# A change to a kernel

A Trainium2 kernel in raw Bass. Each change is traced through the code before it is run; then its result is given, and at the end why.

## The inputs

From the reference program:

~~~python
D_MODEL = 1024
BATCH = 1
SEQ = 256
DEPTH = 2
HEAD_DIM = 64
N_ATTN_HEADS = 8
N_KV_GROUPS = 2
GQA_RATIO = N_ATTN_HEADS // N_KV_GROUPS
ATTN_WIDTH = N_ATTN_HEADS * HEAD_DIM
N_MLP_GROUPS = 8
MLP_WIDTH = N_MLP_GROUPS * HEAD_DIM
MIX_WIDTH = ATTN_WIDTH + MLP_WIDTH
KV_WIDTH = N_KV_GROUPS * HEAD_DIM
N_BRANCH = 3
GATE_WIDTH = N_ATTN_HEADS * N_BRANCH
IN_SIZES = [ATTN_WIDTH] + [KV_WIDTH] * 6 + [GATE_WIDTH, MLP_WIDTH, MLP_WIDTH]
IN_WIDTH = ATTN_WIDTH + 6 * KV_WIDTH + GATE_WIDTH + 2 * MLP_WIDTH
ROT_DIM = HEAD_DIM // 4
ROPE_THETA = 500000.0
CMP_LEN = 32
CMP_STRIDE = 16
CMP_HIDDEN = 256
SEL_LEN = 64
N_SELECT = 16
WINDOW = 512
Q_BLOCK = 128
CHUNK = 128
D_FF = 2816
CONV_WIDTH = 3
PLE_DIM = 256
NORM_EPS = 1e-6
NEG = -1e30
FORCED = 1e9
POOL_WIDTH = 512
POOL_WINDOWS = (2, 4, 8, 16)
POOL_GROUPS = len(POOL_WINDOWS)
POOL_GROUP_DIM = POOL_WIDTH // POOL_GROUPS
GLA_HEADS = 4
GLA_DK = 64
GLA_DV = 128
GLA_KEY_WIDTH = GLA_HEADS * GLA_DK
GLA_GATE_RANK = 16
def setup_inputs(seed=0):
    out = dict(first_inputs(seed))
    for name, value in second_inputs(seed + 1).items():
        if name != "x":
            out[name + "_2"] = value
    return out
def setup_inputs(seed=0):
    import zlib
    import numpy as np
    out = dict(_drawn_inputs(seed))
    spreads = {}
    factors = {'gmlp_ln_g': 3.928,
     'gmlp_ln_b': 8.0,
     'ple_norm_g': 5.652,
     'norm_pre_mix_2': 3.129,
     'norm_post_mix_2': 4.731,
     'norm_pre_ffn_2': 3.718,
     'norm_post_ffn_2': 5.557,
     'pool_scale_2': 6.243,
     'b_gla_a_2': 2.696,
     'gla_norm_2': 8.0,
     'mla_q_norm_2': 8.0,
     'mla_kv_norm_2': 8.0}
    for name, (base, spread) in spreads.items():
        noise = np.random.default_rng([zlib.crc32(name.encode()), seed]).standard_normal(out[name].shape)
        drawn = base * np.exp(spread * noise) if base else spread * noise
        out[name] = __import__('jax').numpy.asarray(drawn.astype(out[name].dtype))
    for name, factor in factors.items():
        out[name] = (out[name] * factor).astype(out[name].dtype)
    return out
~~~

## The kernel

This version passes the check below. Parts that the changes do not touch are left out, as marked.

~~~python
import concourse.bass as bass
from concourse import mybir
from contextlib import ExitStack
F32 = mybir.dt.float32
F32R = mybir.dt.float32r
I32 = mybir.dt.int32
ALU = mybir.AluOpType
ACT = mybir.ActivationFunctionType
AX = mybir.AxisListType
P = 128
SEQ, DM, DEPTH = 256, 1024, 2
TT = SEQ // P
EPS = 1e-6
NEG = -1e30
BLK = 512
UNIT = 2048
RING = 3
KC8 = DM // P
HEADS, HD, GROUPS = 8, 64, 2
W1 = 2328
GATE1, U1, V1 = 1280, 1304, 1816
CMP_N, CMP_HID = 15, 256
# ... lines 23 to 25 left out
GQ, GK, GV, GR, GA, CQ, CKV, KR = 512, 768, 1024, 1536, 2048, 2064, 2448, 2704
QK = 96
D_FF = 2816
FB = 256
# ... lines 30 to 37 left out
class Seen:
    def __init__(self):
        self.n = {}
    def __call__(self, sem, k=1):
        self.n[id(sem)] = self.n.get(id(sem), 0) + k
# ... lines 43 to 67 stand in the diff
    for l in range(DEPTH):
        gate_blocks = blocks_of(Z2, W2)
        matrix(A["w_in_2"][l], KC8, blocks_of(0, Z2) + gate_blocks[0:2])
# ... lines 71 to 79 left out
def two_blocks(nc, A, out):
    units, ffn = unit_plan(A)
    ffn_starts = sorted(u for u, _, _ in ffn.values())
    with ExitStack() as ctx:
# ... lines 84 to 90 left out
        xhi = sb("x_hi", [P, KC8, SEQ], F32R)
        xlo = sb("x_lo", [P, KC8, SEQ], F32R)
# ... lines 93 to 96 left out
        normed = sb("normed", [P, TT, DM])
# ... lines 98 to 111 left out
        trig = sb("trig", [P, 256])
        rope2 = sb("rope2", [P, 2, TT, 16])
        ssq = sb("ssq", [P, 8])
        rstd = sb("rstd", [P, 8])
        mix_rstd = sb("mix_rstd", [P, 8])
        half_neg = sb("half_neg", [P, 8])
        stat = sb("stat", [P, TT, 6])
        mean_var = sb("mean_var", [P, TT, 2])
        nmax = sb("nmax", [P, 2, 2])
        esum = sb("esum", [P, TT, HEADS, 3])
# ... lines 122 to 124 left out
        acc_banks = ctx.enter_context(nc.psum_tensor("acc", [P, 2, TT, BLK], F32))
        acc = acc_banks[:].rearrange("p b t n -> p t b n")
        aux = ctx.enter_context(nc.psum_tensor("aux", [P, 4, BLK], F32))
# ... lines 128 to 131 left out
        e_buf = carve(3072, 1024).rearrange("p (b n) -> p b n", b=2)
        pT = carve(4096, 1024).rearrange("p (b n) -> p b n", b=2)
        hid = carve(3072, 512, 2 * CMP_N).rearrange("p (k n) -> p k n", k=2)
        ecT = carve(3072, 2048, CMP_N).rearrange("p (t h q) -> p t h q", t=TT, h=HEADS)
        attn = carve(6144, 1024).rearrange("p (t n) -> p t n", t=TT)
# ... lines 137 to 139 left out
        mlp = carve(9216, 1024).rearrange("p (t n) -> p t n", t=TT)
        x_cmp = carve(10240, 960).rearrange("p (k c g n) -> p k c g n", k=2, c=16, g=GROUPS)
        part = carve(10240, 1024).rearrange("p (a n) -> p a n", a=2)
# ... lines 143 to 145 left out
        factor = carve(11936, 48).rearrange("p (t h b) -> p t h b", t=TT, h=HEADS)
# ... lines 147 to 154 left out
        rope1_cols = z[:, :, W1:W1 + 320]
        rope1 = rope1_cols.rearrange("p t (a u f) -> p t a u f", a=2, u=ROPE_UNITS)
        rope_c = sb("rope_c", [CMP_N, 2, GROUPS, 8])
# ... lines 158 to 187 left out
        masks_in, tables_in, vecs_in, h_in, out_done = (
            sem(s) for s in ("masks_in", "tables_in", "vecs_in", "h_in", "out_done"))
        small1_in, small2_in, post_in = sem("small1_in"), sem("small2_in"), sem("post_in")
        ple_in, pool_in, pos_in = sem("ple_in"), sem("pool_in"), sem("pos_in")
        setup_done = sem("setup_done")
        tile_done, half_done = sem("tile_done"), sem("half_done")
        sumsq_ready, rstd_ready, normed_ready = sem("sumsq_ready"), sem("rstd_ready"), sem("normed_ready")
        tp_ready, xhi_ready, x_split = sem("tp_ready"), sem("xhi_ready"), sem("x_split")
        acc_out, h_ready = sem("acc_out"), sem("h_ready")
        zc2_done = sem("zc2_done")
        rope_done, gelu_done, ct_ready, xc_sum, xc_hi = (
            sem("rope_done"), sem("gelu_done"), sem("ct_ready"), sem("xc_sum"), sem("xc_hi"))
# ... lines 200 to 204 left out
        ln_var = sem("ln_var")
        sc_ready, sc_shift, sc_exp, ec_ready, ect_ready, ect_out = (
            sem(s) for s in ("sc_ready", "sc_shift", "sc_exp", "ec_ready", "ect_ready", "ect_out"))
        cpv_done, cmp_out, gmlp_out, gate_done = sem("cpv_done"), sem("cmp_out"), sem("gmlp_out"), sem("gate_done")
        s_ready, max_ready, e_ready, pt_ready, pts_ready, pts_ready_dve, pv_done, mixed_ready = (
            sem(s) for s in ("s_ready", "max_ready", "e_ready", "pt_ready", "pts_ready", "pts_ready_dve", "pv_done", "mixed_ready"))
# ... lines 211 to 224 left out
        for which, names in (("first", VECS1), ("second", VECS2)):
# ... lines 226 to 229 left out
        def vec(key, i):
            return vecs[:, g_of[key] + i:g_of[key] + i + 1]
# ... lines 232 to 234 left out
        def first_steps():
            steps = []
            for qt in range(TT):
                for hd in range(HEADS):
                    g = hd // (HEADS // GROUPS)
                    lanes = [dict(q=qT[:, hd, qt * P:(qt + 1) * P], k=kT[:, 2 * br + g, :],
                                  v=z[:, :, 896 + 256 * br + g * HD:896 + 256 * br + (g + 1) * HD],
                                  o=aux[:, (1 + br, (3, 0)[br])[qt], hd * HD:(hd + 1) * HD],
                                  sums=esum[:, qt, hd, 1 + br:2 + br]) for br in range(2)]
                    steps.append(dict(qt=qt, nk=(qt + 1) * P, lanes=lanes))
            return steps
        def second_steps():
            steps = []
            for qt in range(TT):
                for h2 in range(0, HEADS, 2):
                    lanes = [dict(q=mqT[:, hd, qt * P:(qt + 1) * P], k=mkT[:, hd, :], v=m_v[:, :, hd, :],
                                  o=aux[:, 1 + qt, hd * HD:(hd + 1) * HD], sums=m_sum[:, qt, hd:hd + 1])
# ... lines 252 to 257 stand in the diff
            return i * 32 + 16 * (unit // RING + 1)
        block = ctx.enter_context(nc.Block())
        @block.sync
        def _(sp):
# ... lines 262 to 291 left out
            sp.wait_ge(h_ready, 5 * DEPTH * TT)
# ... lines 293 to 295 left out
        def _(pool):
# ... lines 297 to 307 stand in the diff
                    pool.tensor_scalar(rstd[:, t:t + 1], ssq[:, t:t + 1], 1.0 / DM, EPS, ALU.mult, ALU.add)
                    pool.drain()
                    pool.tensor_tensor(rstd[:, t:t + 1], rstd[:, t:t + 1], half_neg[:, 0:1], ALU.pow).then_inc(rstd_ready, 1)
            def residual_roots(counts):
                for t in range(TT):
                    pool.wait_ge(sumsq_ready, seen(sumsq_ready, counts[t]))
# ... lines 314 to 318 left out
            def first_small(l):
                pool.dma_start(ws_raw, A["gmlp_ws"][l].rearrange("g t s -> t g s")).then_inc(small1_in, 16)
                for i, name in enumerate(("gmlp_ln_g", "gmlp_ln_b")):
                    pool.dma_start(ln_gb[:, i], A[name][l].partition_broadcast(P)).then_inc(small1_in, 16)
                pool.dma_start(cmp_w2, A["cmp_w2"][l].rearrange("k (c p) d -> p k c d", p=P)).then_inc(small1_in, 16)
                for kv in range(2):
                    for g in range(GROUPS):
                        pool.dma_start(cmp_b2[:, kv, g], A["cmp_b2"][l, kv].partition_broadcast(CMP_N)).then_inc(small1_in, 16)
                pool.dma_start(p_in, A["p"][l].rearrange("(t p) n -> p t n", p=P)).then_inc(small1_in, 16)
# ... lines 328 to 350 stand in the diff
                inverse_root(TT, DM, 2)
            for l in range(DEPTH):
                inverse_root(TT, DM, 2)
                pool.wait_ge(h_ready, (3 * DEPTH + 2 * l) * TT)
                post_gains(A["norm_post_mix_2"][l], A["norm_post_ffn_2"][l])
                pool.dma_start(b_gla, A["b_gla_a_2"][l].partition_broadcast(P)).then_inc(small2_in, 16)
                pool.dma_start(w_a2, A["w_gla_a2_2"][l]).then_inc(small2_in, 16)
                pool.dma_start(pool_mat, A["c_pool"]).then_inc(pool_in, 16)
                pool.dma_start(w_pool, A["w_pool_2"][l].rearrange("g c d -> c g d")).then_inc(pool_in, 16)
                pool.wait_ge(sumsq_ready, seen(sumsq_ready, 2 * TT))
                pool.tensor_scalar(mix_rstd[:, 0:2], ssq[:, 0:2], 1.0 / 384, EPS, ALU.mult, ALU.add)
# ... lines 362 to 368 stand in the diff
        @block.scalar
        def _(act):
            seen = Seen()
            st = {"split": 0, "unit": 0}
            def split(u):
                s = u % RING
                kc, n = (KC8, FB) if units[u] is None else units[u][1:]
# ... lines 376 to 379 left out
            def split_ahead(more=2):
                top = min(st["unit"] + more, len(units) - 1)
                for f in ffn_starts:
                    if st["split"] <= f + 2:
                        top = min(top, f + 1)
                while st["split"] <= top:
                    split(st["split"])
                    st["split"] += 1
            def sums_of_squares(src, width, at=0, junk=0):
# ... lines 389 to 398 stand in the diff
                    else:
                        for j in range(m):
                            last = act.activation(xhi[:, at + k + j, :], bank[:, j], ACT.Copy, scale=gain(k + j))
                    last.then_inc(xhi_ready, 1)
            def next_block(n_units=2):
                st["unit"] += n_units
                split_ahead(1)
                act.wait_ge(unit_done, st["unit"])
            def scaled_out(i, n, dst, func):
                if i == 0:
                    act.wait_ge(rstd_ready, seen(rstd_ready))
                for t in range(TT):
                    last = act.activation(dst(t), acc[:, t, i % 2, 0:n], func, scale=rstd[:, t:t + 1])
                last.then_inc(acc_out, 1)
            def residual_sum(t, b):
                act.drain()
                act.activation(aux[:, 2 + b], acc[:, t, b], ACT.Square,
                               accum_out=ssq[:, 2 * b + t:2 * b + t + 1]).then_inc(sumsq_ready, 1)
# ... lines 417 to 424 left out
            def ffn_steps(which, l):
# ... lines 426 to 455 left out
                hidden(FSTEPS - 1, (FSTEPS - 1) % 2)
# ... lines 457 to 462 stand in the diff
                    else:
                        act.wait_ge(unit_done, st["unit"])
# ... lines 465 to 471 stand in the diff
                        nk = steps[i]["nk"]
                        act.wait_ge(max_ready, b_max + i + 1)
                        if i >= 2:
                            act.wait_ge(pt_ready, b_pt + i - 1)
                        for a, lane in enumerate(steps[i]["lanes"]):
                            last = act.activation(e[:, i % 2, a * 256:a * 256 + nk], acc[:, 0, i % 2, a * 256:a * 256 + nk],
                                                  ACT.Exp, bias=nmax[:, i % 2, a:a + 1], accum_out=lane["sums"])
                        last.then_inc(e_ready, 1)
                    j = i - 1
                    if j >= 0 and j % 2 == 0:
                        nk = steps[j]["nk"]
                        act.wait_ge(pt_ready, b_pt + j + 1)
# ... lines 484 to 489 stand in the diff
            act.dma_start(vecs[:], A["vecs"]).then_inc(vecs_in, 16)
            act.wait_ge(h_in, 16)
            act.wait_ge(vecs_in, 16)
            for l in range(DEPTH):
                key = lambda name: ("first", l, name)
                if l:
                    act.wait_ge(h_ready, seen(h_ready, TT))
                split_ahead(0)
# ... lines 498 to 506 stand in the diff
                    last = act.activation(zc2[:, t], z[:, t, 512:768].rearrange("p (u d) -> p u d", u=4).unsqueeze(2)
                                          .broadcast_to([P, 4, 2, HD]), ACT.Copy)
                last.then_inc(zc2_done, 1)
# ... lines 510 to 517 stand in the diff
                for i in range(6):
                    act.wait_ge(qk_ready, seen(qk_ready))
                    t, which = i % 2, i // 2
# ... lines 521 to 527 stand in the diff
                act.wait_ge(hidT_ready, seen(hidT_ready))
                for kv in range(2):
                    for c2 in range(2):
                        last = act.activation(hT[:, kv, c2], acc[:, 1, kv, c2 * 30:(c2 + 1) * 30], ACT.Gelu_apprx_tanh,
# ... lines 532 to 538 stand in the diff
                act.activation(ec, ec, ACT.Exp).then_inc(sc_exp, 1)
                act.wait_ge(ect_ready, seen(ect_ready))
                for qt in range(TT):
# ... lines 542 to 553 stand in the diff
                st["unit"] += 2
# ... lines 555 to 678 left out
        def _(dve):
            seen = Seen()
            st = {"split": 0, "unit": 0}
            def split(u):
                s = u % RING
                kc, n = (KC8, FB) if units[u] is None else units[u][1:]
# ... lines 685 to 687 left out
            def split_ahead(more=2):
                top = min(st["unit"] + more, len(units) - 1)
                for f in ffn_starts:
                    if st["split"] <= f + 2:
                        top = min(top, f + 1)
                while st["split"] <= top:
                    split(st["split"])
                    st["split"] += 1
            def normalize(src, width, at=0, to=0):
# ... lines 697 to 706 stand in the diff
                        last = dve.tensor_tensor(xlo[:, at + k:at + k + m, :], bank[:, 0:m], hi, ALU.subtract)
                    else:
                        for j in range(m):
                            last = dve.scalar_tensor_tensor(xlo[:, at + k + j, :], bank[:, j], gain(k + j), hi[:, j],
                                                            ALU.mult, ALU.subtract)
                    last.then_inc(x_split, 1)
            def gained(i, t, b):
                cols = slice(b * BLK, (b + 1) * BLK)
# ... lines 715 to 728 left out
            def ffn_steps(which, l):
# ... lines 730 to 768 left out
                if which == "first":
# ... lines 770 to 776 stand in the diff
                        nk, qt = steps[i]["nk"], steps[i]["qt"]
                        dve.wait_ge(s_ready, b_s + i + 1)
                        lanes = lanes_of(acc[:, 0, i % 2])
                        dve.tensor_tensor(lanes[:, :, qt * P:nk], lanes[:, :, qt * P:nk],
                                          causal.unsqueeze(1).broadcast_to([P, 2, P]), ALU.add)
                        dve.drain()
                        dve.tensor_reduce(nmax[:, i % 2], lanes[:, :, 0:nk], AX.X, ALU.max, negate=True).then_inc(max_ready, 1)
                    j = i - 1
                    if j >= 0 and j % 2 == 1:
                        nk = steps[j]["nk"]
                        dve.wait_ge(pt_ready, b_pt + j + 1)
# ... lines 788 to 796 stand in the diff
                dve.tensor_tensor(b, x2, sin, ALU.mult)
# ... lines 798 to 833 left out
            for l in range(DEPTH):
                key = lambda name: ("first", l, name)
                seen(sumsq_ready, TT), seen(rstd_ready)
                split_ahead(0)
                x_low(KC8, lambda k: vec(key("pre_mix_g"), k))
# ... lines 839 to 855 stand in the diff
                    for odd in range(2):
                        rows = slice(odd * HD, (odd + 1) * HD)
                        for g in range(GROUPS):
                            src = aux[rows, kv, g * SEQ:(g + 1) * SEQ].rearrange("p (m c i) -> p i c m", c=8, i=2)[:, odd]
# ... lines 860 to 865 left out
                for kv in range(2):
                    dve.wait_ge(xc_hi, seen(xc_hi))
                    dve.tensor_tensor(x_cmp_split(xlo_flat, kv), x_cmp[:, kv].rearrange("p c g n -> p (c g n)"),
                                      x_cmp_split(xhi_flat, kv).bitcast(F32), ALU.subtract).then_inc(xc_split, 1)
# ... lines 870 to 873 left out
                for a in range(2):
# ... lines 875 to 893 stand in the diff
                dve.tensor_tensor(v, v, ln_gb[:, 1].unsqueeze(1).broadcast_to([P, TT, 512]), ALU.add).then_inc(ln_done, 1)
# ... lines 895 to 897 left out
                dve.tensor_tensor(kcv, aux[0:CMP_N, 2, 0:256].rearrange("p (k g d) -> p k g d", k=2, g=GROUPS), cmp_b2, ALU.add)
                dve.drain()
# ... lines 900 to 906 stand in the diff
                        aux[:, g // 4, (g % 4) * P:(g % 4 + 1) * P].rearrange("p (t d) -> p t d", t=TT),
                        vec(key("gmlp_bs"), g), z[:, :, U1 + g * HD:U1 + (g + 1) * HD], ALU.add, ALU.mult)
                last.then_inc(gmlp_out, 1)
# ... lines 910 to 916 left out
                dve.tensor_tensor(ec, ec, cmax[:].unsqueeze(3).broadcast_to([P, TT, HEADS, CMP_N]), ALU.subtract).then_inc(sc_shift, 1)
                dve.wait_ge(sc_exp, seen(sc_exp))
                for t in range(TT):
                    dve.tensor_tensor(ec[:, t], ec[:, t], cmp_mask[:, 1, t].unsqueeze(1).broadcast_to([P, HEADS, CMP_N]), ALU.mult)
                dve.drain()
# ... lines 922 to 963 stand in the diff
# ... lines 964 to 980 left out
                for nb in range(2):
                    st["unit"] += 2
# ... lines 983 to 988 stand in the diff
                    else:
                        dve.wait_ge(unit_done, st["unit"])
                    cols = slice(nb * BLK, (nb + 1) * BLK)
                    dve.tensor_tensor(normed[:, :, cols], acc[:, :, nb, :], ple_gate[:, :, cols], ALU.mult).then_inc(acc_out, 1)
                    dve.drain()
                    dve.tensor_tensor(h[:, :, cols], h[:, :, cols], normed[:, :, cols], ALU.add).then_inc(h_ready, 1)
                seen(acc_out, 2 * 2 + 2 + 2)
                split_ahead()
            for l in range(DEPTH):
                key = lambda name: ("second", l, name)
                def gated(nb, b, first):
# ... lines 1000 to 1002 left out
                    cols = slice(nb * BLK, (nb + 1) * BLK)
# ... lines 1004 to 1096 left out
                dve.wait_ge(acc_out, seen(acc_out, 4 + 2 + 2))
# ... lines 1098 to 1100 left out
                dve.tensor_copy(kf[:, :, :, 64:96], kr.unsqueeze(2).broadcast_to([P, TT, HEADS, 32])).then_inc(mrope_done, 1)
                for nb in range(2):
                    gated(nb, 1, False)
# ... lines 1104 to 1109 stand in the diff
                    last = dve.tensor_tensor(normed[:, t, 512:1024].rearrange("p (h d) -> p h d", d=HD),
                                             aux[:, 1 + t].rearrange("p (h d) -> p h d", d=HD),
                                             m_sum[:, t].unsqueeze(2).broadcast_to([P, HEADS, HD]), ALU.mult)
                last.then_inc(normed_ready, 1)
# ... lines 1114 to 1139 left out
        def _(pe):
            seen = Seen()
            st = {"unit": 0}
            out_n = {"n": 0}
            def weights(u):
                return whi[:, u % RING], wlo[:, u % RING]
            def three(o, xs, ws, start, stop, **kw):
                (xh, xl), (wh, wl) = xs, ws
# ... lines 1148 to 1154 stand in the diff
                    if i >= 2:
                        pe.wait_ge(acc_out, base + i - 1)
                    nks = sum(kc for kc, n in unit_cols)
                    k = 0
                    for kc, n in unit_cols:
                        u = st["unit"]
                        pe.wait_ge(lo_ready, u + 1)
                        wh, wl = weights(u)
                        apart = tiles_apart and i == len(blocks) - 1 and k + kc == nks
                        order = ([(c, t) for t in range(TT) for c in range(kc)] if apart
                                 else [(c, t) for c in range(kc) for t in range(TT)])
                        for c, t in order:
                            if i == 0 and pairs and (k + c) % 2 == 0 and t == 0:
                                pe.wait_ge(pairs, seen(pairs))
                            rows = slice(t * P, (t + 1) * P)
                            last = three(acc[:, t, (i + bank) % 2, 0:n], (x[0][:, k + c, rows], x[1][:, k + c, rows]),
                                         (wh[:, c * n:(c + 1) * n], wl[:, c * n:(c + 1) * n]),
                                         k + c == 0, k + c == nks - 1, skip_group_check=True)
                            if apart and (c, t) == (kc - 1, 0):
                                last.then_inc(tile_done, 1)
# ... lines 1175 to 1180 stand in the diff
                u = st["unit"]
                pe.wait_ge(lo_ready, u + 1)
                wh, wl = weights(u)
                if pairs:
                    pe.wait_ge(pairs, seen(pairs))
                for nb in range(2):
                    for c in range(2):
                        cols = slice(c * DM + nb * BLK, c * DM + (nb + 1) * BLK)
# ... lines 1189 to 1192 left out
                    if blocks_apart and nb == 0:
                        last.then_inc(half_done, 1)
# ... lines 1195 to 1201 stand in the diff
                        pe.wait_ge(x_split, n - 1)
# ... lines 1203 to 1209 stand in the diff
            turned = {"n": 0}
            def full(nblocks, nunits_kc=4):
                return [[(4, BLK), (4, BLK)] for _ in range(nblocks)]
            def ffn_steps(which, l):
                u0 = ffn[which, l][0]
                fs0 = seen.now(f_split)
                pe.wait_ge(acc_out, out_n["n"])
                def up(j_unit, u, par):
                    for part in range(2):
                        pe.wait_ge(lo_ready, j_unit + (part + 1))
                        wh, wl = weights(u + part)
                        for c2 in range(2):
                            for k in range(KC8):
                                cols = slice(k * FB + c2 * P, k * FB + (c2 + 1) * P)
# ... lines 1224 to 1262 left out
            def attention(steps, e, pt):
                b_e, b_pts, b_dve = seen.now(e_ready), seen.now(pts_ready), seen.now(pts_ready_dve)
                n = len(steps)
                for i in range(n + 2):
# ... lines 1267 to 1275 left out
                    if 0 <= j < n:
                        pe.wait_ge(e_ready, b_e + j + 1)
                        for a in range(2):
                            for kt in range(steps[j]["nk"] // P):
                                c0 = a * 256 + kt * P
# ... lines 1281 to 1283 left out
                    if 0 <= j < n:
# ... lines 1285 to 1293 left out
                        last.then_inc(pv_done, 1)
# ... lines 1295 to 1297 left out
            for l in range(DEPTH):
                if l:
                    pe.wait_ge(h_ready, 3 * TT * l)
# ... lines 1301 to 1308 stand in the diff
                        for t in range(TT):
                            last = pe.transpose(aux[:, kv, g * SEQ + t * P:g * SEQ + (t + 1) * P],
# ... lines 1311 to 1313 left out
                for i in range(6):
# ... lines 1315 to 1317 left out
                    for j in range(4):
# ... lines 1319 to 1324 stand in the diff
                        u = st["unit"]
# ... lines 1326 to 1328 left out
                        for c in range(8):
                            cols = slice(c * CMP_HID, (c + 1) * CMP_HID)
# ... lines 1331 to 1365 left out
                for t in range(TT):
                    for hd in range(HEADS):
                        c0 = (t * HEADS + hd) * CMP_N
# ... lines 1369 to 1381 left out
                last.then_inc(cpv_done, 1)
# ... lines 1383 to 1391 stand in the diff
                pe.wait_ge(h_ready, (3 * l + 2) * TT)
                turn(h, KC8)
# ... lines 1394 to 1551 left out
    A = {}
# ... lines 1553 to 1555 left out
        A[name] = nc.dram_tensor("in_" + name, a.shape, mybir.dt.from_np(a.dtype), kind="ExternalInput").ap()
# ... lines 1557 to 1560 left out
~~~

## The check

Each version is built for the chip and then run in the instruction-level simulator with its race detector on. The run must end, and the outputs must be finite and agree with the reference within bounds. A version can fail by a data race, a semaphore race, a deadlock, NaN or inf, wrong values, a read of memory that it has not written, or a refusal by the build. The simulator fills memory that was never written with NaN and refuses most reads of bytes that still belong to an earlier tile.

## Change 1, to the kernel above

~~~diff
--- before.py
+++ after.py
@@ -43,25 +43,26 @@
         return self.n[id(sem)]
     def now(self, sem):
         return self.n.get(id(sem), 0)
+W1_BLOCKS = ((V1, W1 - V1), (0, BLK), (BLK, BLK), (2 * BLK, U1 - 2 * BLK), (U1, V1 - U1))
 def blocks_of(lo, hi):
     return [(a, min(BLK, hi - a)) for a in range(lo, hi, BLK)]
 def unit_plan(A):
     units, ffn = [], {}
     def cols(w, k0, k1, c0, n):
         return (w[k0 * P:k1 * P, c0:c0 + n].rearrange("(k p) n -> p k n", p=P), k1 - k0, n)
-    def matrix(w, nk, blocks):
+    def matrix(w, nk, blocks, k_starts=(0, 4)):
         for c0, n in blocks:
-            for k0 in range(0, nk, 4):
+            for k0 in [k for k in k_starts if k < nk]:
                 units.append(cols(w, k0, min(k0 + 4, nk), c0, n))
     def ffn_units(key, up, down):
         ffn[key] = (len(units), up, down)
         units.extend([None] * FUNITS)
     for l in range(DEPTH):
-        matrix(A["w_in"][l], KC8, blocks_of(0, W1))
+        matrix(A["w_in"][l], KC8, W1_BLOCKS)
         for kv in range(2):
             for half in range(2):
                 units.append(cols(A["cmp_w1"][l, kv], half * 8, half * 8 + 8, 0, CMP_HID))
-        matrix(A["w_o"][l], KC8, blocks_of(0, DM))
+        matrix(A["w_o"][l], KC8, blocks_of(0, DM), k_starts=(4, 0))
         ffn_units(("first", l), A["w_up"][l], A["w_down"][l])
         matrix(A["w_ple_gate"][l], KC8, blocks_of(0, DM))
         units.append(cols(A["w_ple_proj"][l], 0, 2, 0, DM))
@@ -252,6 +253,10 @@
                              for hd in (h2, h2 + 1)]
                     steps.append(dict(qt=qt, nk=(qt + 1) * P, lanes=lanes))
             return steps
+        def aux_banks(n):
+            return aux[:, n % 2, :]
+        def acc_second(n):
+            return acc[:, n % 2, 1, :]
         def lanes_of(bank):
             return bank.rearrange("p (a n) -> p a n", a=2)
         def arrival(i, unit):
@@ -297,11 +302,12 @@
             seen = Seen()
             pool.memset(half_neg[:], -0.5).then_inc(setup_done, 1)
             pool.memset(zero_row[:], 0.0).then_inc(setup_done, 1)
-            def inverse_root(n, width, k, dst=rstd):
+            def inverse_root(n, width, k, at=0, dst=rstd):
                 pool.wait_ge(sumsq_ready, seen(sumsq_ready, n))
-                pool.tensor_scalar(dst[:, 0:k], ssq[:, 0:k], 1.0 / width, EPS, ALU.mult, ALU.add)
+                cols = slice(at, at + k)
+                pool.tensor_scalar(dst[:, cols], ssq[:, cols], 1.0 / width, EPS, ALU.mult, ALU.add)
                 pool.drain()
-                pool.tensor_tensor(dst[:, 0:k], dst[:, 0:k], half_neg[:, 0:k], ALU.pow).then_inc(rstd_ready, 1)
+                pool.tensor_tensor(dst[:, cols], dst[:, cols], half_neg[:, cols], ALU.pow).then_inc(rstd_ready, 1)
             def tile_roots():
                 for t in range(TT):
                     pool.wait_ge(sumsq_ready, seen(sumsq_ready))
@@ -328,23 +334,24 @@
             def post_gains(a, b):
                 pool.dma_start(post_g[:, 0], a.partition_broadcast(P)).then_inc(post_in, 16)
                 pool.dma_start(post_g[:, 1], b.partition_broadcast(P)).then_inc(post_in, 16)
+            pool.dma_start(rope1_cols, A["c_rope1"]).then_inc(tables_in, 16)
+            pool.dma_start(rope_c[:], A["c_rope_c"]).then_inc(tables_in, 16)
+            pool.dma_start(trig[:, 0:2].bitcast(I32), A["positions_2"]).then_inc(pos_in, 16)
+            pool.dma_start(trig[:, 2:18], A["c_inv_freq"].partition_broadcast(P)).then_inc(pos_in, 16)
             pool.wait_ge(setup_done, 2)
             for l in range(DEPTH):
                 inverse_root(TT, DM, 2)
-                if l:
-                    pool.wait_ge(h_ready, 3 * TT * l)
-                else:
-                    pool.dma_start(rope1_cols, A["c_rope1"]).then_inc(tables_in, 16)
-                    pool.dma_start(rope_c[:], A["c_rope_c"]).then_inc(tables_in, 16)
-                    pool.dma_start(trig[:, 0:2].bitcast(I32), A["positions_2"]).then_inc(pos_in, 16)
-                    pool.dma_start(trig[:, 2:18], A["c_inv_freq"].partition_broadcast(P)).then_inc(pos_in, 16)
-                first_small(l)
-                post_gains(A["post_mix_g"][l], A["post_ffn_g"][l])
                 pool.wait_ge(ln_var, seen(ln_var))
                 pool.tensor_scalar(rstd[:, 4:6], mean_var[:, :, 1], 1.0, EPS, ALU.mult, ALU.add)
                 pool.drain()
                 pool.tensor_tensor(rstd[:, 4:6], rstd[:, 4:6], half_neg[:, 0:2], ALU.pow).then_inc(rstd_ready, 1)
-                inverse_root(2 * TT, 512, 4)
+                if l:
+                    pool.wait_ge(h_ready, 3 * TT * l)
+                first_small(l)
+                post_gains(A["post_mix_g"][l], A["post_ffn_g"][l])
+                inverse_root(TT, 512, 2, 2)
+                inverse_root(1, 512, 1, 0)
+                inverse_root(1, 512, 1, 1)
                 residual_roots((3, 1))
                 tile_roots()
                 residual_roots((2, 2))
@@ -362,7 +369,7 @@
                 pool.tensor_scalar(mix_rstd[:, 2:4], ssq[:, 2:4], 1.0 / 256, EPS, ALU.mult, ALU.add)
                 pool.drain()
                 pool.tensor_tensor(mix_rstd[:, 0:4], mix_rstd[:, 0:4], half_neg[:, 0:4], ALU.pow).then_inc(rstd_ready, 1)
-                inverse_root(1, 128, 8, mix_rstd)
+                inverse_root(1, 128, 8, dst=mix_rstd)
                 residual_roots((3, 1))
                 tile_roots()
                 residual_roots((2, 2))
@@ -389,10 +396,10 @@
                 for t in range(TT):
                     act.activation(normed[:, t, junk:junk + width], src(t), ACT.Square,
                                    accum_out=ssq[:, at + t:at + t + 1]).then_inc(sumsq_ready, 1)
-            def x_high(nk, gain, at=0, xhi=xhi):
+            def x_high(nk, gain, at=0, xhi=xhi, banks=aux_banks):
                 for k in range(0, nk, 2):
                     act.wait_ge(tp_ready, seen(tp_ready))
-                    bank = aux[:, (seen.now(tp_ready) - 1) % 2, :].rearrange("p (k s) -> p k s", k=2)
+                    bank = banks(seen.now(tp_ready) - 1).rearrange("p (k s) -> p k s", k=2)
                     m = min(2, nk - k)
                     if gain is None:
                         last = act.activation(xhi[:, at + k:at + k + m, :], bank[:, 0:m], ACT.Copy)
@@ -457,6 +464,7 @@
                 for sm in (gu_ready, hc_conv, fa_ready):
                     seen(sm, FSTEPS) if which == "first" or sm is not hc_conv else None
                 st["unit"] = u0 + FUNITS
+                split_ahead(1)
                 for t in range(TT):
                     if t == 0:
                         act.wait_ge(tile_done, seen(tile_done))
@@ -465,7 +473,7 @@
                     for b in range(2):
                         residual_sum(t, b)
                 seen(rstd_ready, TT)
-            def attention(steps, e, pt):
+            def attention(steps, e, pt, between={}):
                 b_max, b_pt, b_pv = seen.now(max_ready), seen.now(pt_ready), seen.now(pv_done)
                 for i in range(len(steps) + 1):
                     if i < len(steps):
@@ -484,6 +492,8 @@
                         if j >= 2:
                             act.wait_ge(pv_done, b_pv + j - 1)
                         act.activation(pt(j % 2)[:, :, 0:nk], lanes_of(acc[:, 1, j % 2])[:, :, 0:nk], ACT.Copy).then_inc(pts_ready, 1)
+                    if i in between:
+                        between[i]()
                 for sm in (max_ready, pt_ready, pv_done):
                     seen(sm, len(steps))
             act.dma_start(masks[:], A["c_masks"]).then_inc(masks_in, 16)
@@ -498,9 +508,10 @@
                 x_high(KC8, lambda k: vec(key("pre_mix_g"), k))
                 sums_of_squares(lambda t: h[:, t], DM)
                 split_ahead()
-                for i, (c0, n) in enumerate(blocks_of(0, W1)):
+                for i, (c0, n) in enumerate(W1_BLOCKS[:-1]):
                     next_block()
-                    scaled_out(i, n, lambda t: z[:, t, c0:c0 + n], ACT.Copy)
+                    scaled_out(i, n, lambda t: z[:, t, c0:c0 + n], ACT.Copy if i else ACT.Gelu_apprx_tanh)
+                seen(rstd_ready)
                 split_ahead()
                 act.drain()
                 for t in range(TT):
@@ -510,8 +521,9 @@
                 if l == 0:
                     act.wait_ge(ang_ready, 1)
                     act.activation(rope2[:].rearrange("p a t f -> p (a t f)"), trig[:, 128:192], ACT.Sin).then_inc(trig_done, 1)
+                next_block()
+                scaled_out(len(W1_BLOCKS) - 1, BLK, lambda t: z[:, t, U1:V1], ACT.Gelu_apprx_tanh)
                 act.activation(z[:, :, GATE1:U1], z[:, :, GATE1:U1], ACT.Tanh, scale=0.5).then_inc(gate_done, 1)
-                act.activation(z[:, :, V1:W1], z[:, :, V1:W1], ACT.Gelu_apprx_tanh).then_inc(gelu_done, 1)
                 for kv in range(2):
                     act.wait_ge(xc_sum, seen(xc_sum))
                     act.activation(x_cmp_split(xhi_flat, kv), x_cmp[:, kv].rearrange("p c g n -> p (c g n)"), ACT.Copy).then_inc(xc_hi, 1)
@@ -521,7 +533,6 @@
                     src = aux[0:HD, 2 + i % 2, :].rearrange("p (h s) -> p h s", h=4)
                     dst = kT[:, :, t * P:(t + 1) * P] if which == 2 else qT[:, which * 4:which * 4 + 4, t * P:(t + 1) * P]
                     act.activation(dst, src, ACT.Copy, scale=1.0 if which == 2 else HD ** -0.5).then_inc(qk_out, 1)
-                act.activation(z[:, :, U1:V1], z[:, :, U1:V1], ACT.Gelu_apprx_tanh).then_inc(gelu_done, 1)
                 for kv in range(2):
                     next_block()
                     act.activation(hid[:, kv], acc[0:2 * CMP_N, 0, kv, 0:CMP_HID], ACT.Copy).then_inc(hid_out, 1)
@@ -532,7 +543,6 @@
                                               bias=vec(key("cmp_b1"), kv * 2 + c2))
                 last.then_inc(hT_out, 1)
                 act.wait_ge(kcT_ready, seen(kcT_ready))
-                seen(rstd_ready)
                 act.activation(kcT, aux[0:HD, 3, 0:30].rearrange("p (g n) -> p g n", g=2), ACT.Copy).then_inc(kcT_out, 1)
                 split_ahead()
                 act.wait_ge(sc_shift, seen(sc_shift))
@@ -542,12 +552,17 @@
                     last = act.activation(ecT[:, qt].rearrange("p (a h) q -> p a (h q)", a=2),
                                           acc[0:CMP_N, qt], ACT.Copy)
                 last.then_inc(ect_out, 1)
-                attention(first_steps(), e_buf, lambda b: lanes_of(pT[:, b]))
-                act.wait_ge(mixed_ready, seen(mixed_ready))
-                sums_of_squares(lambda t: attn[:, t], 512)
+                act.wait_ge(gmlp_out, seen(gmlp_out))
                 sums_of_squares(lambda t: mlp[:, t], 512, at=2, junk=512)
-                seen(rstd_ready)
-                x_high(KC8, lambda k: vec(key("attn_out_g"), k) if k < 4 else vec(key("mlp_out_g"), k - 4))
+                def attention_sum(t):
+                    act.wait_ge(mixed_ready, seen(mixed_ready))
+                    act.activation(normed[:, t, 0:512], attn[:, t], ACT.Square,
+                                   accum_out=ssq[:, t:t + 1]).then_inc(sumsq_ready, 1)
+                attention(first_steps(), e_buf, lambda b: lanes_of(pT[:, b]), {HEADS + 4: lambda: attention_sum(0)})
+                x_high(4, lambda k: vec(key("mlp_out_g"), k), banks=acc_second)
+                attention_sum(1)
+                seen(rstd_ready, 3)
+                x_high(4, lambda k: vec(key("attn_out_g"), k), at=4)
                 next_block()
                 for t in range(TT):
                     residual_sum(t, 0)
@@ -697,10 +712,10 @@
                 for t in range(TT):
                     last = dve.tensor_scalar(normed[:, t, to:to + width], src(t), rstd[:, at + t:at + t + 1], None, ALU.mult)
                 return last
-            def x_low(nk, gain, at=0, xhi=xhi, xlo=xlo):
+            def x_low(nk, gain, at=0, xhi=xhi, xlo=xlo, banks=aux_banks):
                 for k in range(0, nk, 2):
                     dve.wait_ge(xhi_ready, seen(xhi_ready))
-                    bank = aux[:, (seen.now(xhi_ready) - 1) % 2, :].rearrange("p (k s) -> p k s", k=2)
+                    bank = banks(seen.now(xhi_ready) - 1).rearrange("p (k s) -> p k s", k=2)
                     m = min(2, nk - k)
                     hi = xhi[:, at + k:at + k + m, :].bitcast(F32)
                     if gain is None:
@@ -770,7 +785,8 @@
                     seen(hc_ready, 4 * FSTEPS)
                 seen(sg_ready, FSTEPS), seen(fhi_ready, FSTEPS)
                 st["unit"] = u0 + FUNITS
-            def attention(steps, pt, after=None):
+                split_ahead(1)
+            def attention(steps, pt, between={}):
                 b_s, b_pt, b_pv = seen.now(s_ready), seen.now(pt_ready), seen.now(pv_done)
                 for i in range(len(steps) + 1):
                     if i < len(steps):
@@ -788,9 +804,10 @@
                         if j >= 2:
                             dve.wait_ge(pv_done, b_pv + j - 1)
                         dve.tensor_copy(pt(j % 2)[:, :, 0:nk], lanes_of(acc[:, 1, j % 2])[:, :, 0:nk]).then_inc(pts_ready_dve, 1)
+                    if i in between:
+                        between[i]()
                 for sm in (s_ready, pt_ready, pv_done):
                     seen(sm, len(steps))
-                dve.wait_ge(pv_done, seen.now(pv_done))
             def rotate(x1, x2, cos, sin, temps):
                 a, b, c, d = temps
                 dve.tensor_tensor(a, x1, cos, ALU.mult)
@@ -839,17 +856,32 @@
                 if l == 0:
                     split_ahead(1)
                     angles()
-                for nb in range(5):
+                for i in range(4):
                     st["unit"] += 2
                     split_ahead(1)
+                    if i == 1:
+                        dve.wait_ge(acc_out, seen(acc_out))
+                        for t in range(TT):
+                            dve.bn_stats(stat[:, t], z[:, t, V1:W1])
+                        dve.drain()
+                        for t in range(TT):
+                            last = dve.bn_aggr(mean_var[:, t], stat[:, t])
+                        last.then_inc(ln_var, 1)
+                    elif i == 2:
+                        dve.wait_ge(rstd_ready, seen(rstd_ready))
+                        for t in range(TT):
+                            dve.tensor_scalar(z[:, t, V1:W1], z[:, t, V1:W1], mean_var[:, t, 0:1], rstd[:, 4 + t:5 + t],
+                                              ALU.subtract, ALU.mult)
                 split_ahead()
                 dve.wait_ge(tables_in, 32)
-                dve.wait_ge(acc_out, seen(acc_out, 5))
+                dve.wait_ge(acc_out, seen(acc_out, 3))
                 dve.wait_ge(zc2_done, seen(zc2_done))
                 heads = z[:, :, 0:ROPE_UNITS * HD].rearrange("p t (u d) -> p t u d", d=HD)
                 for t in range(TT):
                     rotate(heads[:, t, :, 0:8], heads[:, t, :, 8:16], rope1[:, t, 0], rope1[:, t, 1],
                            [rt[:, a, t] for a in range(4)]).then_inc(rope_done, 1)
+                st["unit"] += 2
+                split_ahead(1)
                 pe0 = g_of["first", l, "cmp_pe"]
                 for kv in range(2):
                     dve.wait_ge(ct_ready, seen(ct_ready))
@@ -875,19 +907,6 @@
                     last = dve.tensor_tensor(wsT[:, a * 4:a * 4 + 4], aux[:, a, :].rearrange("p (g s) -> p g s", g=4),
                                              keep_le.unsqueeze(1).broadcast_to([P, 4, P]), ALU.mult)
                 last.then_inc(ws_out, 1)
-                dve.wait_ge(small1_in, 16 * 9 * (l + 1))
-                dve.wait_ge(gelu_done, seen(gelu_done))
-                for t in range(TT):
-                    dve.bn_stats(stat[:, t], z[:, t, V1:W1])
-                dve.drain()
-                for t in range(TT):
-                    last = dve.bn_aggr(mean_var[:, t], stat[:, t])
-                last.then_inc(ln_var, 1)
-                dve.wait_ge(rstd_ready, seen(rstd_ready))
-                for t in range(TT):
-                    dve.tensor_scalar(z[:, t, V1:W1], z[:, t, V1:W1], mean_var[:, t, 0:1], rstd[:, 4 + t:5 + t],
-                                      ALU.subtract, ALU.mult)
-                dve.drain()
                 v = z[:, :, V1:W1]
                 dve.tensor_tensor(v, v, ln_gb[:, 0].unsqueeze(1).broadcast_to([P, TT, 512]), ALU.mult)
                 dve.drain()
@@ -900,7 +919,7 @@
                 rotate(kcv[:, 0, :, 0:8], kcv[:, 0, :, 8:16], rope_c[:, 0], rope_c[:, 1],
                        [rt_c[:, a] for a in range(4)]).then_inc(kcv_out, 1)
                 dve.wait_ge(mix_ready, seen(mix_ready))
-                dve.wait_ge(gelu_done, seen(gelu_done))
+                dve.wait_ge(acc_out, seen(acc_out))
                 for g in range(8):
                     last = dve.scalar_tensor_tensor(
                         mlp[:, :, g * HD:(g + 1) * HD],
@@ -922,42 +941,47 @@
                 dve.tensor_reduce(esum[:, :, :, 0], ec, AX.X, ALU.add).then_inc(ec_ready, 1)
                 dve.drain()
                 gate = z[:, :, GATE1:U1].rearrange("p t (h b) -> p t h b", b=3)
-                def gate_factor(b0, b1):
-                    s, f = esum[:, :, :, b0:b1], factor[:, :, :, b0:b1]
+                def gate_factor(b0, b1, t):
+                    s, f = esum[:, t, :, b0:b1], factor[:, t, :, b0:b1]
                     dve.tensor_scalar(s, s, 1e-30, None, ALU.max)
                     dve.drain()
                     dve.reciprocal(f, s)
                     dve.drain()
-                    dve.tensor_tensor(f, f, gate[:, :, :, b0:b1], ALU.mult)
+                    dve.tensor_tensor(f, f, gate[:, t, :, b0:b1], ALU.mult)
                     dve.drain()
                 def heads_of(ap):
                     return ap.rearrange("p (h d) -> p h d", d=HD)
                 def factor_of(t, b):
                     return factor[:, t, :, b:b + 1].broadcast_to([P, HEADS, HD])
-                gate_factor(0, 1)
+                for t in range(TT):
+                    gate_factor(0, 1, t)
                 dve.wait_ge(cpv_done, seen(cpv_done))
                 for t in range(TT):
                     last = dve.tensor_tensor(heads_of(attn[:, t]), heads_of(aux[:, 3 - t]), factor_of(t, 0), ALU.mult)
                 last.then_inc(cmp_out, 1)
-                attention(first_steps(), lambda b: lanes_of(pT[:, b]))
-                gate_factor(1, 3)
-                for t in range(TT):
+                normalize(lambda t: mlp[:, t], 512, at=2, to=512)
+                def branches(t):
+                    dve.wait_ge(pv_done, pv0 + (t + 1) * HEADS)
+                    gate_factor(1, 3, t)
                     for b in range(2):
                         o = heads_of(aux[:, (1 + b, (3, 0)[b])[t]])
                         dve.tensor_tensor(heads_of(part[:, b]), o, factor_of(t, 1 + b), ALU.mult)
                     dve.drain()
                     dve.tensor_tensor(attn[:, t], attn[:, t], part[:, 0], ALU.add)
                     dve.drain()
-                    last = dve.tensor_tensor(attn[:, t], attn[:, t], part[:, 1], ALU.add)
-                    if t == 0:
-                        dve.drain()
-                last.then_inc(mixed_ready, 1)
+                    dve.tensor_tensor(attn[:, t], attn[:, t], part[:, 1], ALU.add).then_inc(mixed_ready, 1)
+                def normalize_attention(t):
+                    dve.wait_ge(rstd_ready, seen(rstd_ready))
+                    dve.tensor_scalar(normed[:, t, 0:512], attn[:, t], rstd[:, t:t + 1], None, ALU.mult).then_inc(normed_ready, 1)
+                pv0 = seen.now(pv_done)
+                attention(first_steps(), lambda b: lanes_of(pT[:, b]),
+                          {HEADS + 2: lambda: branches(0), 2 * HEADS - 1: lambda: normalize_attention(0)})
+                x_low(4, lambda k: vec(key("mlp_out_g"), k), banks=acc_second)
+                branches(1)
                 split_ahead()
                 seen(sumsq_ready, 2 * TT)
-                dve.wait_ge(rstd_ready, seen(rstd_ready))
-                normalize(lambda t: attn[:, t], 512)
-                normalize(lambda t: mlp[:, t], 512, at=2, to=512).then_inc(normed_ready, 1)
-                x_low(KC8, lambda k: vec(key("attn_out_g"), k) if k < 4 else vec(key("mlp_out_g"), k - 4))
+                normalize_attention(1)
+                x_low(4, lambda k: vec(key("attn_out_g"), k), at=4)
                 dve.wait_ge(post_in, 32 * (l + 1))
                 st["unit"] += 2
                 split_ahead(1)
@@ -983,6 +1007,7 @@
                     split_ahead(1)
                 x_low(2, None)
                 st["unit"] += 1
+                split_ahead(1)
                 for nb in range(2):
                     if nb == 0:
                         dve.wait_ge(half_done, seen(half_done))
@@ -1104,6 +1129,7 @@
                 split_ahead()
                 seen(acc_out, 2)
                 attention(second_steps(), lambda b: lanes_of(m_pT[:, b]))
+                dve.wait_ge(pv_done, seen.now(pv_done))
                 dve.reciprocal(m_sum[:], m_sum[:])
                 dve.drain()
                 for t in range(TT):
@@ -1148,7 +1174,7 @@
                 for n, (x, w) in enumerate(((xh, wh), (xh, wl), (xl, wh))):
                     last = pe.matmul(o, x, w, start=start and n == 0, stop=stop and n == 2, **kw)
                 return last
-            def project(blocks, x=(xhi, xlo), bank=0, pairs=None, tiles_apart=False):
+            def project(blocks, x=(xhi, xlo), bank=0, pairs=None, tiles_apart=False, then=None):
                 base = out_n["n"]
                 pe.wait_ge(acc_out, base) if base else None
                 for i, unit_cols in enumerate(blocks):
@@ -1175,6 +1201,8 @@
                         last.then_inc(unit_done, 1)
                         st["unit"] += 1
                         k += kc
+                        if then and k == kc and i == 0:
+                            then()
                 out_n["n"] += len(blocks)
             def two_blocks_unit(at, pairs, x=(xhi, xlo), blocks_apart=False):
                 pe.wait_ge(acc_out, out_n["n"])
@@ -1195,7 +1223,7 @@
                 last.then_inc(unit_done, 1)
                 st["unit"] += 1
                 out_n["n"] += 2
-            def turn(src, nk, at=0):
+            def turn(src, nk, at=0, banks=aux_banks):
                 for k in range(0, nk, 2):
                     n = turned["n"]
                     if n >= 2:
@@ -1203,7 +1231,7 @@
                     for j in range(min(2, nk - k)):
                         for t in range(TT):
                             c0 = at + (k + j) * P
-                            last = pe.transpose(aux[:, n % 2, j * SEQ + t * P:j * SEQ + (t + 1) * P],
+                            last = pe.transpose(banks(n)[:, j * SEQ + t * P:j * SEQ + (t + 1) * P],
                                                 src[:, t, c0:c0 + P], ident)
                     last.then_inc(tp_ready, 1)
                     turned["n"] += 1
@@ -1301,8 +1329,8 @@
                 else:
                     pe.wait_ge(h_in, 16)
                 turn(h, KC8)
-                project([[(4, n), (4, n)] for c0, n in blocks_of(0, W1)], pairs=x_split)
-                pe.wait_ge(acc_out, out_n["n"])
+                project([[(4, n), (4, n)] for c0, n in W1_BLOCKS[:-1]], pairs=x_split)
+                project(full(1))
                 pe.wait_ge(zc2_done, seen(zc2_done))
                 for kv in range(2):
                     for g in range(GROUPS):
@@ -1319,6 +1347,7 @@
                         c0 = (which * 4 + j) * HD if which < 2 else 768 + (j // 2) * 256 + (j % 2) * HD
                         last = pe.transpose(aux[0:HD, 2 + i % 2, j * P:(j + 1) * P], z[:, t, c0:c0 + HD], ident)
                     last.then_inc(qk_ready, 1)
+                pe.wait_ge(acc_out, out_n["n"])
                 for kv in range(2):
                     pe.wait_ge(xc_split, seen(xc_split))
                     for half in range(2):
@@ -1383,9 +1412,11 @@
                 pe.wait_ge(cmp_out, seen(cmp_out))
                 pe.wait_ge(gmlp_out, seen(gmlp_out))
                 attention(first_steps(), e_buf, lambda b: lanes_of(pT[:, b]))
-                pe.wait_ge(normed_ready, seen(normed_ready))
-                turn(normed, KC8)
-                project(full(2), pairs=x_split, tiles_apart=True)
+                turn(normed, 4, at=512, banks=acc_second)
+                def turn_attention():
+                    pe.wait_ge(normed_ready, seen(normed_ready, TT))
+                    turn(normed, 4)
+                project(full(2), pairs=x_split, tiles_apart=True, then=turn_attention)
                 pe.wait_ge(normed_ready, seen(normed_ready, 2))
                 turn(normed, KC8)
                 ffn_steps("first", l)
~~~

### Trace

1. Hunks in diff order.
 - `W1_BLOCKS`, `matrix(..., k_starts)`: weight unit order; V1 columns first, U1 last; `w_o` halves loaded as 4 then 0.
 - `aux_banks`, `acc_second`: PSUM bank selectors `aux[:, n % 2]` and `acc[:, n % 2, 1]`.
 - Pool `inverse_root` gains `at`; touches `rstd`/`mix_rstd` columns.
 - Pool setup DMAs move to the front; `first_small` moves after the `ln_var` step; three mix roots replace one, in columns 2:4, 0, 1.
 - `mix_rstd` call uses `dst=`.
 - ACT: `x_high` banks, `split_ahead(1)`, `attention(between)`, W1 loop with Gelu fused, last W1 block later, `gelu_done` dropped, mix sums split into mlp, attention 0 and attention 1.
 - DVE: `x_low` banks, `attention(between)` without its final `pv_done` wait, layer-norm statistics inside the W1 loop, old layer-norm block with its `small1_in` and `gelu_done` waits removed, `gmlp` waits `acc_out`, per-tile gate factors, `branches`, `normalize_attention`, early `normalize` of mlp, and a `pv_done` wait for the second attention.
 - PE: `project(then)`, `turn(banks)`, two W1 projects, later `acc_out` wait, mlp turned before attention.

2. W1 blocks: (1816,512), (0,512), (512,512), (1024,280), (1304,512). 512+512+512+280+512 = 2328 = W1, so every column is covered once. Each takes two units of four chunks, ten units as before. PE runs four blocks, then `full(1)`, also two units. ACT runs four `next_block`s and a fifth later; DVE advances `st["unit"]` by 2 four times and then once more. `base` for the fifth block is 4, even, so `i % 2` = 0 on both PE and ACT (`len(W1_BLOCKS) - 1` = 4). Units and banks agree.

3. Layer norm. ACT writes block 0 (V1) to z with Gelu, increments `acc_out`; at i == 1 DVE waits `acc_out` by one, takes `bn_stats`, drains, aggregates, increments `ln_var`. Pool waits `ln_var`, writes `rstd[:, 4:6]`, increments `rstd_ready`; DVE at i == 2 waits for it. ACT needs only the first `rstd_ready` for block 0, so no cycle arises. ACT takes `seen(rstd_ready)` for the second count. This part closes.

4. Does the removed `dve.wait_ge(small1_in, 16 * 9 * (l + 1))` leave `ln_gb` unordered? `small1_in` collects 1+2+1+4+1 = 9 DMAs on one semaphore. The multiplication by `ln_gb` now follows the `wsT` copies, which read transposes of `ws_raw`, a DMA on the same semaphore. The DMA page of the Trainium skill says that a partial count on a shared semaphore does not tell which transfer has landed, so a sound wait by PE must be for all nine. PE's wait there is on a left-out line, and no verdict is drawn from this place. The removed drain between normalising z and the multiply has the rotations and the drain inside `rotate` in between.

5. `gmlp` on DVE reads the U1 columns after `acc_out`: DVE's counts are 1, then 3, then 1, making 5 for five blocks. The fifth is the U1 Gelu. The dropped `gelu_done` wait is covered.

6. The mix roots, counted per layer on `rstd_ready`. Pool increments: 1 for pre-mix; 2 for layer norm; 3 for mlp (columns 2:4, `inverse_root(TT, 512, 2, 2)`); 4 for attention tile 0; 5 for attention tile 1. ACT counts 1 + 1 + 3 = 5, which agrees.

7. DVE's counts. `seen(sumsq_ready, TT), seen(rstd_ready)` gives 1. The wait at i == 2 gives 2. Then, after `last.then_inc(cmp_out, 1)`, comes `normalize(lambda t: mlp[:, t], 512, at=2, to=512)`. Does `normalize` wait inside? Its `def` is line 696 and the hunk starting at old line 697 shows its whole body: `for t in range(TT):`, `last = dve.tensor_scalar(...)`, `return last`. There is no wait. The old code had `dve.wait_ge(rstd_ready, seen(rstd_ready))` above the two `normalize` calls; it was deleted from that place. So DVE reads `rstd[:, 2:4]` holding a count of 2, while the write carries count 3.

8. Is the read ordered some other way? The writer chain is: DVE `gmlp_out`, ACT `act.wait_ge(gmlp_out, ...)` after `ect_out`, ACT Square of mlp with `sumsq_ready`, Pool `tensor_scalar` and `pow` into `rstd[:, 2:4]`. DVE's last wait before the read is `cpv_done`, which PE raises after consuming `ecT` (`ect_out`). ACT raises `ect_out` before its mlp squares, so `cpv_done` covers neither the squares nor the Pool write. Nothing orders the Pool write against the DVE read. In parallel, `sums_of_squares(lambda t: mlp[:, t], 512, at=2, junk=512)` writes `normed[:, t, 512:1024]` on ACT, and `normalize(..., to=512)` writes the same bytes on DVE: a second unordered pair, write against write.

9. Does a later wait repair the count? `normalize_attention(0)` waits for count 3, the mlp root, although it reads `rstd[:, 0:1]`, which carries count 4. `normalize_attention(1)` waits for 4 while needing 5 for `rstd[:, 1:2]`. The lag thus goes on: the attention reads are also one root early, and the DVE total of 4 against 5 leaves it one behind in what follows. The Trainium skill's overview says that engines run in parallel and that unsynchronised access to the same memory is a hazard.

10. Remaining places. mlp turns: n = 4, 5 use `acc[:, 0, 1]` and `acc[:, 1, 1]`. The last scores in the first bank were consumed before `e_ready`, and the last pT bank before the `pts` waits, so PE's writes are ordered. Project block 0 goes to bank index 0 of each tile, apart from these, and block 1 to index 1 only after `x_split` of the mlp chunks. The k order, unit first with chunks 4 to 7 of `w_o`, matches `mlp_out_g` filling x chunks 0 to 3. `turn_attention` runs at `k == kc` = 4, before chunks 4 to 7 are read, and each pair waits `x_split`.

11. Attention hooks: `branches(0)` runs at i = 10 and waits `pv0 + 8`; PE can complete step 7's products from copies DVE made at i = 8. ACT's hook at i = 12 waits `mixed_ready`, raised at DVE's i = 10, so no cycle appears. The normalising hook at i = 15 waits a count already due.

12. Weighing: the fault of steps 7 and 8 lies in the first layer and rests on fully printed code. It is unordered on every schedule, whatever the timing. Unwritten `rstd[:, 2:4]` on an early read would be a symptom of the same gap; the race detector is expected to name the unordered accesses first. The forecast is a data race between Pool or ACT and DVE on `rstd[:, 2:4]` or `normed`.

Verdict before the run: it fails with a data race (chance of passing: 4 in 100).

### Result

The version failed with a data race.

~~~text
RaceCondition: Single-core race (core 0)
READ(rstd) without proper synchronization with prior op WRITE(rstd) which is Pool instruction #28, but this READ is only synchronized with Pool instructions through #15.
Prior Instruction I-624 :  PL TensorTensor out=[dt.float32@rstd_set+2:[[8, 128], [1, 2]]] in=[dt.float32@rstd_set+2:[[8, 128], [1, 2]], dt.float32@half_neg_set+2:[[8, 128], [1, 2]]] op=AluOpType.pow  update:S[rstd_ready]++1
Current Instruction I-2824 : DVE TensorScalarPtr out=[dt.float32@normed_set+512:[[2048, 128], [1, 512]]] in=[dt.float32@area_set+9216:[[12288, 128], [1, 512]], dt.float32@rstd_set+2:[[8, 128], [1, 1]]] op0=AluOpType.mult reverse0=False op1=AluOpType.bypass reverse1=False apply_transpose=False is_tensor_scalar_addr=False is_scalar_tensor_tensor=False is_tensor_tensor_scan=False negate_second_output=False 
~~~

## Trying a fix

Steps 7 to 9 found this fault. The message's DVE TensorScalarPtr I-2824 is the mlp `normalize`, reading `rstd+2` into `normed+512`; the prior write is Pool's I-624, #28, with DVE synchronised through #15. DVE must take the third `rstd_ready` count there.

~~~diff
--- before.py
+++ after.py
@@ -960,4 +960,5 @@
                     last = dve.tensor_tensor(heads_of(attn[:, t]), heads_of(aux[:, 3 - t]), factor_of(t, 0), ALU.mult)
                 last.then_inc(cmp_out, 1)
+                dve.wait_ge(rstd_ready, seen(rstd_ready))
                 normalize(lambda t: mlp[:, t], 512, at=2, to=512)
                 def branches(t):
~~~

The third count follows ACT's mlp squares and Pool's root, so both the `rstd` read and the `normed` overwrite become ordered. The two later waits become 4 and 5, matching the attention roots. No cycle appears: those squares need `gmlp_out`, raised earlier, and precede ACT's attention. The risk is a second fault, chiefly the dropped `small1_in` wait, which rests on left-out lines. Chance of passing: 84 in 100.

The patched version passed the check.

The run confirms the restored wait: the detector reports no race in the patched version, which was not run on a chip. The patch cures the fault. DVE now waits for the mlp root before its first attention step. An entry for step 2 of `between` in DVE's `attention` call is another place for the wait and the call. The dropped `small1_in` wait was not tested alone.

## Why change 1 failed

The rule that decides the case is the code's count: `rstd_ready` shows a root ready to a reader whose own wait, or a wait that its own waits follow, reaches that root's count; `normalize` contains no wait, and no wait before it reaches the third count. Before the change one `dve.wait_ge(rstd_ready, seen(rstd_ready))` stood above both `normalize` calls and covered all four columns. The Trainium skill's overview calls unsynchronised access by parallel engines a real hazard, so on a chip DVE could read the mlp columns before Pool has written them (not run).

The trace in hindsight. The forecast before the run was right, and steps 7 and 8 decided it. Step 2 gives a false reason for a true result: `base` feeds only the `acc_out` waits. PE takes index 0 from `(i + bank) % 2` with `i` = 0 in the second `project` call, while ACT takes it from `i` = 4. The cover of `cpv_done` in step 8 leans on left-out PE lines, so step 12 says too much with "fully printed code"; the message confirms that nothing ordered the pair. Step 4's wait for `ln_gb` stayed open on left-out lines; the patched version keeps those lines and raises no complaint there. ACT's square against DVE's write of `normed` in step 8 and the attention reads one root early in step 9 are both gone by the same restored wait. In the patched version the hook at `i` = 15 waits for the root that follows ACT's hook at `i` = 12; ACT needs nothing later from DVE, so step 11's finding of no cycle still stands.

To carry over. When one wait that served several readers is split up and a counting semaphore gains increments, list producer increments and each consumer's counts side by side, and check that every moved reader is ordered after the increment that covers the data it reads, by its own wait or by another one before it.
